# A change to a kernel

A Trainium2 kernel in raw Bass. Each change is traced through the code before it is run; then its result is given, and at the end why.

## The inputs

From the reference program:

~~~python
D_MODEL = 1024
BATCH = 1
SEQ = 256
DEPTH = 2
N_A = DEPTH // 2
N_B = DEPTH - N_A
CONV_WIDTH = 31
N_HEADS = 8
HEAD_DIM = 64
V_DIM = 2 * HEAD_DIM
QK_WIDTH = 2 * N_HEADS * HEAD_DIM
V_WIDTH = N_HEADS * V_DIM
N_BUCKETS = 32
MAX_DISTANCE = 128
Q_BLOCK = 128
N_EXPERTS = 16
N_GROUPS = 4
EXPERTS_PER_GROUP = N_EXPERTS // N_GROUPS
TOP_K = 2
D_EXPERT = 512
ALPHA = (2.0 * DEPTH) ** 0.25
BETA = (8.0 * DEPTH) ** -0.25
LN_EPS = 1e-5
DEPTH_2 = 1
ATTN_HEADS = 8
ATTN_KV_GROUPS = 2
IDX_HEADS = 4
IDX_DIM = 64
TOPK_MAX = 256
NUM_BUCKETS = 32
HGRN_HEADS = 4
HGRN_DIM = 128
HGRN_CHUNK = 64
CONV_W = 512
CONV_K = 3
D_FF = 4 * D_MODEL
ATTN_W = ATTN_HEADS * HEAD_DIM
KV_W = ATTN_KV_GROUPS * HEAD_DIM
HGRN_W = HGRN_HEADS * HGRN_DIM
N_BRANCH = 3
EPS = 1e-6
SPLITS = (ATTN_W, KV_W, KV_W,
          IDX_HEADS * IDX_DIM, IDX_DIM, IDX_HEADS,
          HGRN_W, HGRN_W, HGRN_W, HGRN_W,
          CONV_W, CONV_W, CONV_W,
          N_BRANCH * D_MODEL)
def setup_inputs(seed=0):
    out = dict(first_inputs(seed))
    for name, value in second_inputs(seed + 1).items():
        if name != "x":
            out[name + "_2"] = value
    return out
def setup_inputs(seed=0):
    import zlib
    import numpy as np
    out = dict(_drawn_inputs(seed))
    spreads = {}
    factors = {'b_subln_g': 2.743,
     'q_norm_g_2': 8.0,
     'k_norm_g_2': 8.0,
     'hgrn_norm_g_2': 8.0,
     'ln_mlp_g_2': 3.355}
    for name, (base, spread) in spreads.items():
        noise = np.random.default_rng([zlib.crc32(name.encode()), seed]).standard_normal(out[name].shape)
        drawn = base * np.exp(spread * noise) if base else spread * noise
        out[name] = __import__('jax').numpy.asarray(drawn.astype(out[name].dtype))
    for name, factor in factors.items():
        out[name] = (out[name] * factor).astype(out[name].dtype)
    return out
~~~

## The kernel

This version passes the check below. Parts that the changes do not touch are left out, as marked.

~~~python
from contextlib import ExitStack
import math
import concourse.bass as bass
from concourse import mybir
F32 = mybir.dt.float32
F32R = mybir.dt.float32r
I32 = mybir.dt.int32
ALU = mybir.AluOpType
ACT = mybir.ActivationFunctionType
AX = mybir.AxisListType.X
P = 128
D = 1024
T = 256
NT = T // P
KD = D // P
HALF = 512
RING = 3
# ... lines 18 to 25 stand in the diff
EXPERTS = 16
GROUPS = 4
PER_GROUP = EXPERTS // GROUPS
PAIRS = EXPERTS // 2
CAP = 64
ROUNDS = T // CAP
MOE_RING = (0, 1, 3, 4, 2, 5, 6, 7)
MOE_FIRST = ((0, 5, 6, 7, 1, 4, 2, 3), (4, 5, 6, 7, 0, 1, 2, 3))
ALPHA = (2.0 * LAYERS) ** 0.25
# ... lines 35 to 41 left out
HH = 4
# ... lines 43 to 47 left out
           6: ("gates", 5)}
C_AQ, C_AK, C_IQ, C_IK, C_HQ, C_HF, C_HI, C_HG, C_CB, C_CC, C_CH, C_GATES = (
    0, 512, 768, 1024, 1092, 1604, 2116, 2628, 3140, 3652, 4164, 4676)
IKW = C_HQ - C_IK
# ... lines 52 to 57 stand in the diff
        def sb(name, shape, dt=F32):
            return ctx.enter_context(nc.sbuf_tensor(name, shape, dt))
        sems = {}
        def sem(name):
            if name not in sems:
                sems[name] = ctx.enter_context(nc.semaphore(name))
            return sems[name]
        ring = sb("ring", [P, RING, BLK])
# ... lines 66 to 68 left out
        for i in range(2):
            with nc.sbuf_tensor(f"rows{i}", [P, 2, D], F32) as gains:
                rows.append(gains)
            mhT = sb(f"mhT{i}", [P, 2, 4, T])
            mhT_hi.append(mhT[:, 0, :, :])
            mhT_lo.append(mhT[:, 1, :, :])
        ident = sb("ident", [P, P])
        ones = sb("ones", [P, P])
        mean_w = sb("mean_w", [P, P])
        earlier = sb("earlier", [P, P])
# ... lines 79 to 85 stand in the diff
        eps_rms = sb("eps_rms", [P, 1])
        lam = sb("lam", [P, 8])
        subg = sb("subg", [P, VD])
        qg = sb("qg", [P, HD])
        kg = sb("kg", [P, HD])
        hng = sb("hng", [P, VD])
        tables = sb("tables", [33, 2 * HEADS])
        stats = sb("stats", [P, NT, 2, 6])
# ... lines 94 to 102 left out
        x_hi = sb("x_hi", [P, KD, T])
        x_lo = sb("x_lo", [P, KD, T])
        slots = [ring[:, i, :] for i in range(RING)] + [wslots[:, i, :] for i in range(2)]
        slots += [arena[:, i * BLK:(i + 1) * BLK] for i in range(3)]
        def carve(start):
            at = [start]
            def take(*shape):
                n = math.prod(shape)
                view = arena[:, at[0]:at[0] + n]
                at[0] += n
                assert at[0] <= ARENA, at[0]
                names = "abc"[:len(shape)]
                if len(shape) > 1:
                    view = view.rearrange(f"p ({' '.join(names)}) -> p {' '.join(names)}",
                                          **dict(zip(names, shape)))
                return view
# ... lines 119 to 140 stand in the diff
        sel_u = take(2, NT, P)
        sel_T = take(2, T)
        beats = take(NG, PER_GROUP, PER_GROUP)
        ties = take(NG, PER_GROUP, PER_GROUP)
        router_x = carve(take.at[0])(KD, T)
# ... lines 146 to 150 left out
        take = carve(0)
# ... lines 152 to 162 left out
        take = carve(0)
# ... lines 164 to 208 left out
        take = carve(0)
# ... lines 210 to 212 left out
        def tiny(*shape):
            n = math.prod(shape)
            v = small[:, at[0]:at[0] + n]
            at[0] += n
            assert at[0] <= small.shape[1], at[0]
            if len(shape) > 1:
                names = "abcd"[:len(shape)]
                v = v.rearrange(f"p ({' '.join(names)}) -> p {' '.join(names)}", **dict(zip(names, shape)))
            return v
# ... lines 222 to 243 left out
        qkms = tiny(NT, 10)
        qkstd = tiny(NT, 10)
        aneg = tiny(2, 2)
        asum = tiny(NT, HEADS)
        ainv = tiny(NT, HEADS)
        top8 = tiny(8)
        iws = tiny(NT, IDX_HEADS)
        hms = tiny(NT, HH)
# ... lines 252 to 257 stand in the diff
        banks = [ctx.enter_context(nc.psum_tensor(f"bank{i}", [P, HALF], F32)) for i in range(8)]
        bank_ready = [sem(f"bank{i}_ready") for i in range(8)]
        bank_free = [sem(f"bank{i}_free") for i in range(8)]
        uses, count = {}, [0] * 8
        def use(label, b):
            uses[label] = (b, count[b], 0)
            count[b] += 1
# ... lines 265 to 277 left out
        def bank(label):
            return banks[uses[label][0]]
        def claim(pe, label, i=0):
            if uses[label][1] or uses[label][2]:
                pe.wait_ge(bank_free[uses[label][0]], nth(label, i))
        def ready(eng, label, i=0):
            eng.wait_ge(bank_ready[uses[label][0]], nth(label, i) + 1)
        def freed(eng, label, i=0):
            eng.wait_ge(bank_free[uses[label][0]], nth(label, i) + 1)
        def full(ins, label):
            ins.then_inc(bank_ready[uses[label][0]], 1)
        def free(ins, label):
            ins.then_inc(bank_free[uses[label][0]], 1)
# ... lines 291 to 313 left out
        def use_scatter(l, u):
            for t in range(NT):
                for h in range(2):
                    use(("sc", l, u, t, h), 4 + h)
        lin = [0]
        def use_lin(label):
            use(label, lin[0] % 4)
# ... lines 321 to 342 stand in the diff
        use_transposes("ln0")
        use_moe(0)
        use_transposes("ln1")
        for n in range(KD):
            use_lin(("k", n))
        for n in range(KD):
            use_lin(("q", n))
        for half in range(2):
# ... lines 351 to 359 left out
        for half in range(2):
# ... lines 361 to 423 left out
        def add(label, src, cols, read, per=0, slot=None):
            if slot is None:
                slot = dense_n[0] % RING
                dense_n[0] += 1
            blocks[label] = dict(slot=slot, turn=slot_n[slot], before=held[slot], src=src, cols=cols, read=read, per=per)
            slot_n[slot] += 1
            held[slot] = (label, 0)
            order.append(label)
# ... lines 432 to 435 left out
        def wide(w, c0, n):
            return w[:, c0:c0 + n].rearrange("(k p) n -> p k n", p=P)
        def deep(w):
            return w.rearrange("(k p) n -> p k n", p=P)
# ... lines 440 to 446 stand in the diff
        def expert_rows(l, kind):
            return a[f"moe_w_{kind}"][l].rearrange("e (k p) n -> p e k n", p=P)
        def add_moe(l):
            for n, (kind, e) in enumerate(MOE_BLOCKS):
                read = ("y", l, e // 2, 1) if kind == "down" else (kind, l, e // 2)
                add((kind, l, e), expert_rows(l, kind)[:, e, :, :], D if kind == "down" else HALF, read,
# ... lines 453 to 456 left out
        for half in range(2):
            add(("k", half), wide(wkv, half * HALF, HALF), HALF, ("k", 4 * half + 3))
        for half in range(2):
            add(("q", half), wide(wq, half * HALF, HALF), HALF, ("q", 4 * half + 3))
        for half in range(2):
            add(("v", half), wide(wkv, D + half * HALF, HALF), HALF, ("v", half, NT - 1))
        for half in range(2):
# ... lines 464 to 472 left out
        for name, c0 in (("cc", C_CC), ("ch", C_CH), ("cb", C_CB)):
# ... lines 474 to 481 left out
        MLP_ORDER = [("mu", 0), ("mu", 1), ("md", 0), ("md", 1)]
        mlp_slots = [(dense_n[0] + m) % RING for m in (0, 1, 0, 2)]
        for (kind, j), where in zip(MLP_ORDER, mlp_slots):
# ... lines 485 to 496 left out
        def nth_split(label, i=0):
# ... lines 498 to 520 left out
        def low(eng, ops, label, hb, i=0):
            eng.wait_ge(hi_made[hb], nth_split(label, i) + 1)
            first, later = split_before[label]
            if hb == 0 and first is not None:
                eng.wait_ge(lo0_read, nth_split(label, i))
            elif first is not None:
                if isinstance(i, int) and i == 0:
                    multiplied(eng, *first)
                elif later is not None:
                    multiplied(eng, later, i - 1)
                else:
                    multiplied(eng, first[0], i)
            ops.tensor_tensor(part(w_lo, label, hb).bitcast(F32R), ring_half(label, hb), part(w_hi, label, hb),
                              ALU.subtract).then_inc(lo_made[hb], 1)
# ... lines 535 to 538 left out
        def landed(pe, label, i=0):
            b = blocks[label]
            pe.wait_ge(slot_landed[b["slot"]], 16 * (b["turn"] + 1) + 16 * b["per"] * i)
        def was_read(eng, label, i=0):
# ... lines 543 to 563 left out
        def _(sp):
# ... lines 565 to 576 left out
            def experts(l):
                first = [(MOE_BLOCKS[n][0], l, MOE_BLOCKS[n][1]) for n in MOE_FIRST[l]]
# ... lines 579 to 595 left out
                def over_loads(r, u, n):
                    for kind in ("gate", "up", "down"):
                        for half in range(2):
                            src = expert_rows(l, kind)[:, bass.ds(2 * u + half, 1), :, :].rearrange("p e k n -> p (e k) n")
                            sp.dma_start(over_block(kind, half), src).then_inc(sem(f"over_loads{l}"), 16)
# ... lines 601 to 615 left out
            def load_mlp(m, i):
                kind, j = MLP_ORDER[m]
                if kind == "mu":
                    src = wmu[:, :, bass.ds(i * 2 + j, 1), :].rearrange("p k j n -> p k (j n)")
                else:
                    src = wmd[:, bass.ds(i * 2 + j, 1), :, :].rearrange("p j k n -> p (j k) n")
# ... lines 622 to 634 left out
        def _(pool):
            g = nc.gpsimd
            g.memset(ident[:], 0.0).then_inc(sem("c0"), 1)
            g.memset(ones[:], 1.0).then_inc(sem("c0"), 1)
            g.memset(mean_w[:], 1.0 / D).then_inc(sem("consts"), 1)
            g.memset(eps_ln[:], LN_EPS).then_inc(sem("consts"), 1)
            g.memset(one1, 1.0).then_inc(sem("consts"), 1)
            g.memset(eps_rms[:], RMS_EPS).then_inc(sem("consts"), 1)
            pool.wait_ge(sem("c0"), 2)
            g.affine_select(out=ident[:], in_=ident[:], compare_op=ALU.not_equal, fill=1.0, base=0,
                            pattern=[[-1, P]], channel_multiplier=1).then_inc(sem("ident"), 1)
            def par(dst, src, name):
                pool.dma_start(dst, src).then_inc(sem(name), 16)
# ... lines 648 to 663 left out
            g.memset(hpad[:, :, 0:CONV - 1], 0.0).then_inc(sem("hpad0"), 1)
# ... lines 665 to 673 left out
            for n, b in enumerate(LEVELS):
                m = blockmask[:, n, :].rearrange("p (c b) -> p c b", b=b)
                src = ones[:].rearrange("p (c b) -> p c b", b=b)
# ... lines 677 to 695 left out
                    load_rows(n + 2)
            def load_rows(n):
                l = n // 2
                gsrc, bsrc = (a["ln_mix_g"], a["ln_mix_b"]) if n % 2 == 0 else (a["ln_ffn_g"], a["ln_ffn_b"])
# ... lines 700 to 711 stand in the diff
            for table in range(2):
                pool.dma_start(shifted[:, table, :].rearrange("p (h k) -> p h k", h=HEADS),
                               bass.AP(lines, table * HEADS * BIAS_LINE, [[1, P], [BIAS_LINE, HEADS], [1, T]]))\
                    .then_inc(sem("shifted"), 16)
            for q in range(4):
                freed(pool, ("bias", 1, q))
# ... lines 718 to 735 left out
            for label in ("ch", "cb", "hg", *[("gates", j) for j in range(6)], ("out", 0)):
                for hb in range(2):
                    low(pool, g, label, hb)
        @blk.scalar
        def _(act):
            s = nc.scalar
            def par(dst, src, name):
# ... lines 743 to 749 stand in the diff
                if gain is None:
                    return copy(dst, src)
                if shift is None:
                    return s.activation(dst, src, ACT.Copy, scale=pcol[:, gain + c:gain + c + 1])
                return s.activation(dst, src, ACT.Identity, scale=pcol[:, gain + c:gain + c + 1],
                                    bias=pcol[:, shift + c:shift + c + 1])
# ... lines 756 to 761 left out
            def high_T(name, gain=None, shift=None):
                for b in range(4):
                    ready(act, (name, b))
                    for c in (2 * b, 2 * b + 1):
                        last = scaled(x_hi[:, c, :].bitcast(F32R), bank((name, b))[:, c % 2 * T:c % 2 * T + T], c, gain,
                                      shift)
                    last.then_inc(sem("x_hi"), 1)
            def high(label, hb, i=0):
                if hb == 0:
                    landed(act, label, i)
                if splits[label] != (0, 0):
                    act.wait_ge(hi_read[hb], nth_split(label, i))
                copy(part(w_hi, label, hb).bitcast(F32R), ring_half(label, hb)).then_inc(hi_made[hb], 1)
            def highs(label, i=0):
                for hb in range(2):
                    high(label, hb, i)
            def std(n, eps):
# ... lines 779 to 862 stand in the diff
                def gathered(u, b):
                    ready(act, ("xg", l, u, b))
                    free(copy(xg[u % 2][:, 4 * b:4 * b + 4, :], bank(("xg", l, u, b))[:].rearrange("p (c n) -> p c n", c=4)),
                         ("xg", l, u, b))
# ... lines 867 to 880 left out
                def over_copies(r, u, n):
# ... lines 882 to 890 left out
                    s.activation(sg[:, 0, :], banks[0][:], ACT.Silu).then_inc(sem(f"over_copies{l}"), 1)
                    act.wait_ge(sem(f"over_products{l}"), 5 * n - 2)
                    copy(hxT[:, 0, :, :], banks[7][:].rearrange("p (j n) -> p j n", j=4)).then_inc(sem(f"over_copies{l}"), 1)
# ... lines 894 to 924 left out
            def weights(u):
# ... lines 926 to 928 left out
                for m in range(2):
                    s.activation(prob[:, u % 2, m, 0:n], logit[:, u % 2, m, 0:n], ACT.Exp,
                                 bias=dneg[:, u % 2, m:m + 1], accum_out=dsum[:, u % 2, m:m + 1])\
# ... lines 932 to 973 left out
            s.activation(qkstd, qkms, ACT.Sqrt, scale=1.0 / HD, bias=eps_rms[:]).then_inc(sem("qk_std"), 1)
# ... lines 975 to 996 left out
            s.activation(ez, ez, ACT.Exp, scale=-1.0).then_inc(sem("hz"), 1)
            act.wait_ge(sem("hz"), 2)
            s.activation(ez, ez, ACT.Ln, bias=one1[:]).then_inc(sem("hz"), 1)
            s.activation(kk, zf, ACT.Sigmoid, scale=-1.0).then_inc(sem("hk"), 1)
# ... lines 1001 to 1017 left out
            def weights2(qt, u):
# ... lines 1019 to 1021 left out
                for j in range(2):
                    s.activation(s2[:, u % 2, j, 0:n], s2[:, u % 2, j, 0:n], ACT.Exp,
                                 bias=aneg[:, u % 2, j:j + 1],
# ... lines 1025 to 1096 left out
        def _(pe):
            mm, tr = nc.tensor.matmul, nc.tensor.transpose
# ... lines 1099 to 1109 left out
            def split_product(label, units, w_moves, xh=x_hi, xl=x_lo, i=0, bias=None, start=True, stop=True,
                              between=None):
                rows_ = half_rows(label)
                for hb in range(2):
                    if hb and between is not None:
                        between()
                    pe.wait_ge(lo_made[hb], nth_split(label, i) + 1)
                    wide_ = dict(n=blocks[label]["cols"])
                    wh, wl = (part(w, label, hb).rearrange("p (k n) -> p k n", **wide_).bitcast(F32R) for w in (w_hi, w_lo))
                    for u, (use_, cols, xs, ws) in enumerate(units):
                        if hb == 0 and start:
                            claim(pe, use_, i)
                        for n, (x_, w_) in enumerate(((xh, wh), (xl, wh), (xh, wl))):
                            for k in range(rows_):
                                xk = x_[:, hb * rows_ + k, xs].bitcast(F32R)
                                wk = w_[:, k, ws]
                                still, moving = (xk, wk) if w_moves else (wk, xk)
                                last = mm(bank(use_)[:, 0:cols], still, moving, start=start and (hb, n, k) == (0, 0, 0),
                                          stop=stop and (hb, n, k) == (1, 2, rows_ - 1) and bias is None)
                            if n == 1 and u == len(units) - 1:
                                last.then_inc(hi_read[hb], 1)
                        if hb == 0 and u == len(units) - 1:
                            last.then_inc(lo0_read, 1)
                        if hb:
                            if bias is not None:
                                last = mm(bank(use_)[:, 0:cols], ones[0:1, :], bias, start=False, stop=True)
                            if blocks[label]["read"] != "md_read":
                                full(last, use_)
                            elif u == len(units) - 1:
                                last.then_inc(sem("md_read"), 1)
            def linear_tok(name, label, cols=HALF, bias=None, i=0, between=None):
                whole = name if isinstance(name, tuple) else (name,)
                split_product(label, [((*whole, t), cols, slice(t * P, (t + 1) * P), slice(0, cols)) for t in range(NT)],
                              True, i=i, bias=bias, between=between)
            def linear_T(name, label, n0=0):
                split_product(label, [((name, n0 + n), T, slice(0, T), slice(n * P, (n + 1) * P)) for n in range(4)],
                              False)
# ... lines 1147 to 1173 stand in the diff
                last = tr(bank("taps")[:, n * 124:(n + 1) * 124], wst[0:124, n, :], ident[0:124, 0:124])
            full(last, "taps")
            pe.wait_ge(sem("consts"), CONSTS)
            pe.wait_ge(sem("table_ahead"), 1)
# ... lines 1178 to 1227 stand in the diff
                have_T(name)
            def experts(l):
                n = f"ln{2 * l}"
                claim(pe, ("router", l))
                pe.wait_ge(sem("par_router"), 32)
                for t in range(NT):
                    for k in range(KD):
                        last = mm(bank(("router", l))[:, t * EXPERTS:(t + 1) * EXPERTS], router_x[:, k, t * P:(t + 1) * P],
# ... lines 1236 to 1524 left out
            def mlp(i, first=False, last_=False):
# ... lines 1526 to 1534 left out
                for j in range(2):
                    for t in range(NT):
                        freed(pe, ("mT", j, t), i)
                    split_product(("md", j), [(("md", t, h), HALF, slice(t * P, (t + 1) * P), slice(h * HALF, (h + 1) * HALF))
                                              for t in range(NT) for h in range(2)], True, mhT_hi[j], mhT_lo[j], i,
                                  start=first and j == 0, stop=last_ and j == 1,
                                  between=None if j else lambda: hidden_T(1))
# ... lines 1542 to 1546 left out
        def _(dve):
            v = nc.vector
            chain = [0]
            def link(ins):
                chain[0] += 1
                ins.then_inc(sem("dve_chain"), 1)
                dve.wait_ge(sem("dve_chain"), chain[0])
            def lows(label, i=0):
                for hb in range(2):
                    low(dve, v, label, hb, i)
# ... lines 1557 to 1565 left out
            def low_T(name, gain=None, shift=None):
                for b in range(4):
                    low_Ts[0] += 1
                    dve.wait_ge(sem("x_hi"), low_Ts[0])
# ... lines 1570 to 1582 left out
                    else:
                        for c in (2 * b, 2 * b + 1):
                            last = v.scalar_tensor_tensor(x_lo[:, c, :].bitcast(F32R),
                                                          bank((name, b))[:, c % 2 * T:c % 2 * T + T],
                                                          pcol[:, gain + c:gain + c + 1], x_hi[:, c, :],
                                                          ALU.mult, ALU.subtract)
                    free(last, (name, b))
            def bcast(x, *shape):
# ... lines 1591 to 1633 stand in the diff
            dve.wait_ge(sem("conv_over"), 1)
            lows(("pw2", 1))
            for half in range(2):
                for t in range(NT):
                    ready(dve, ("pw2", half, t))
                    r = res[:, t, half * HALF:(half + 1) * HALF]
                    free(v.tensor_tensor(r, r, bank(("pw2", half, t))[:], ALU.add), ("pw2", half, t))
            def layer_norm(n):
                for t in range(NT):
                    for h in range(2):
                        ins = v.bn_stats(stats[:, t, h, :], res[:, t, h * HALF:(h + 1) * HALF])
# ... lines 1645 to 1657 left out
            def experts(l):
# ... lines 1659 to 1716 left out
                def scattered(u):
                    for t in range(NT):
                        for h in range(2):
# ... lines 1720 to 1722 left out
                            if u == 0:
                                ins = v.scalar_tensor_tensor(res[:, t, cols], xtok[:, t, cols], ALPHA, b, ALU.mult, ALU.add)
                            else:
                                ins = v.tensor_tensor(res[:, t, cols], res[:, t, cols], b, ALU.add)
# ... lines 1727 to 1808 left out
            def difference(u):
# ... lines 1810 to 1817 left out
                v.scalar_tensor_tensor(diffp[:, u % 2, 0:n], prob[:, u % 2, 0, 0:n], dinv[:, u % 2, 0:1],
                                       prob[:, u % 2, 1, 0:n], ALU.mult, ALU.subtract).then_inc(sem("diffp"), 1)
# ... lines 1820 to 1880 left out
            for t in range(NT):
# ... lines 1882 to 1886 left out
                ins = v.tensor_reduce(qkms[:, t, 8:10], asq[:, 0:P].rearrange("p (h d) -> p h d", h=2), AX, ALU.add)
                if t == 0:
                    link(ins)
            ins.then_inc(sem("qk_ms"), 1)
# ... lines 1891 to 1893 left out
            for t in range(NT):
# ... lines 1895 to 1899 left out
                for twice in range(2):
                    ins = v.tensor_tensor(kd[:, t, :, twice * HD:(twice + 1) * HD], o, bcast(kg[:].unsqueeze(1), 2, HD),
                                          ALU.mult)
            ins.then_inc(sem("qk_norm"), 1)
# ... lines 1904 to 1919 left out
            for qt in range(NT):
# ... lines 1921 to 1925 left out
                for hh in range(1, IDX_HEADS):
                    ins = v.scalar_tensor_tensor(acc, relus[:, hh, 0:n], iws[:, qt, hh:hh + 1], acc, ALU.mult, ALU.add)
                    if hh < IDX_HEADS - 1:
                        link(ins)
                ins.then_inc(sem("isc"), 1)
# ... lines 1931 to 1946 left out
            for c in range(4):
                tap = [pcol[:, R_CW2 + j * 4 + c:R_CW2 + j * 4 + c + 1] for j in range(3)]
# ... lines 1949 to 1994 left out
            v.tensor_copy(mark, eps_ln[:]).then_inc(sem("hqk"), 1)
            def masked_in(n):
                for t in range(NT):
# ... lines 1998 to 2000 left out
                    src = bank(("lev", n, t))[:].rearrange("p (h t) -> p h t", h=HH)
                    free(v.tensor_tensor(attT[:, t] if n == 0 else masked, src, m, ALU.mult), ("lev", n, t))
                    freed(dve, ("lev", n, t))
                    if n:
                        ins = v.tensor_tensor(attT[:, t], attT[:, t], masked, ALU.add)
                        if n == len(LEVELS):
                            ins.then_inc(sem("att"), 1)
# ... lines 2008 to 2010 left out
            def decayed(n, b):
# ... lines 2012 to 2016 left out
                if b > CHUNK:
                    ins = v.tensor_copy(e_[:, :, half:], g_[:, :, half:])
                else:
                    ins = v.tensor_tensor(e_[:, :, half:], g_[:, :, half:], mid, ALU.subtract)
                ins.then_inc(sem("hdiff"), 1)
# ... lines 2022 to 2054 left out
            for br in range(3):
                for t in range(NT):
                    for h in range(2):
# ... lines 2058 to 2063 left out
                        if br:
                            freed(dve, ("branch", br, t, h))
                            ins = v.tensor_tensor(m, m, g_, ALU.add)
                            if (br, t, h) == (2, NT - 1, 1):
                                ins.then_inc(sem("mixed"), 1)
# ... lines 2069 to 2072 left out
            for h in range(2):
                if h:
                    low(dve, v, ("mu", 0), 0, 0)
                for t in range(NT):
# ... lines 2077 to 2079 left out
                    if h:
                        freed(dve, ("out", h, t))
                        v.tensor_copy(mark, eps_ln[:]).then_inc(sem("mixed_in"), 1)
# ... lines 2083 to 2112 left out
            for t in range(NT):
# ... lines 2114 to 2116 left out
                ins.then_inc(sem("result"), 1)
# ... lines 2118 to 2147 left out
~~~

## The check

Each version is built for the chip and then run in the instruction-level simulator with its race detector on. The run must end, and the outputs must be finite and agree with the reference within bounds. A version can fail by a data race, a semaphore race, a deadlock, NaN or inf, wrong values, a read of memory that it has not written, or a refusal by the build. The simulator fills memory that was never written with NaN and refuses most reads of bytes that still belong to an earlier tile.

## Change 1, to the kernel above

~~~diff
--- before.py
+++ after.py
@@ -18,8 +18,11 @@
 BLK = 4096
 LAYERS = 2
 CONV = 31
-DVE_CHUNKS = ((0, 1, 2, 3),)
-PE_CHUNKS = (4, 5, 6, 7)
+PE_CHUNKS = (5, 6, 7)
+DIAGS = 6
+TAPS_AHEAD = 10
+DVE_TAPS = 5 * CONV
+FOUR_DONE = 4 * CONV + CONV - TAPS_AHEAD
 HEADS = 8
 HD = 64
 VD = 128
@@ -52,6 +55,8 @@
 R_CLG, R_CLB, R_BDW, R_MIXG, R_MIXB, R_FFNG, R_FFNB, R_MIX2, R_MLP2, R_CW2 = (
     0, 8, 16, 24, 40, 56, 72, 88, 96, 104)
 R_ROWS = 116
+R_B1 = R_ROWS
+B1_ROWS = 16
 def program(nc, a, out):
     ctx = ExitStack()
     with ctx:
@@ -79,7 +84,7 @@
         iota = sb("iota", [P, CAP])
         lower_e = sb("lower_e", [P, PER_GROUP, PER_GROUP])
         first_g = sb("first_g", [P, GROUPS])
-        pcol = sb("pcol", [P, R_ROWS])
+        pcol = sb("pcol", [P, R_ROWS + B1_ROWS])
         rw = sb("rw", [P, KD, EXPERTS])
         rbias = sb("rbias", [P, EXPERTS])
         eps_ln = sb("eps_ln", [P, 1])
@@ -119,22 +124,21 @@
             take.at = at
             return take
         take = carve(0)
-        glu = take(NT, D)
-        gate_in = take(2, HALF)
-        b1row = take(2 * D)
-        diag = take(len(PE_CHUNKS), P)
+        sig = take(4, T)
+        diag = take(DIAGS, P)
         b2row = take(D)
         hpad = take(KD, CONV - 1 + T)
         conv = take(KD, T)
-        squares = carve(0)(KD, T)
+        squares = take(KD, T)
         cstd = take(2, T)
         wst = take(2, P)
         onehot = take(BIAS_LINE)
+        params = take(2, P)
+        wdw = take(CONV * KD)
+        take = carve(3 * BLK)
         line = take(BIAS_LINE)
         shifted = take(2, HEADS * T)
         reverse = take(P)
-        params = take(P)
-        wdw = take(CONV * KD)
         lamb = take(4, HD)
         NG = NT * GROUPS
         take = carve(3 * BLK)
@@ -252,6 +256,7 @@
         hstd = tiny(NT, HH)
         one1 = tiny(1)
         mark = tiny(1)
+        ahead = tiny(1)
         over_any = [sb(f"over_any{l}", [1, 1], I32) for l in range(LAYERS)]
         lines = nc.dram_tensor("bias_lines", (2 * HEADS, BIAS_LINE), F32, kind="Internal")
         biases = nc.dram_tensor("biases", (P, 2, HEADS * T), F32, kind="Internal")
@@ -321,22 +326,20 @@
             lin[0] += 1
         use_transposes("x")
         for half in range(2):
-            for kind in ("a", "g"):
-                for t in range(NT):
-                    use_lin(("pw1", kind, half, t))
-            if half == 0:
-                use("params", 6)
-                use("taps", 7)
-                use("line", 5)
-            for b in range(2):
-                use(("glu", half, b), 4 + b)
+            for b, kind in ((0, "a"), (4, "g")):
+                if (half, kind) == (0, "g"):
+                    use("params", 4)
+                    use("taps", 5)
+                    use("line", 6)
+                for n in range(4):
+                    use(("pw1", kind, half, n), b + n)
         for n, c in enumerate(PE_CHUNKS):
             use(("tap", c), 4 + n)
+        use("conv_mean", 0)
+        use("conv_var", 1)
         for table in range(2):
             for q in range(4):
                 use(("bias", table, q), 4 + q)
-        use_lin("conv_mean")
-        use_lin("conv_var")
         for half in range(2):
             for t in range(NT):
                 use_lin(("pw2", half, t))
@@ -440,7 +443,7 @@
         w1 = a["a_w_pw1"][0]
         for half in range(2):
             for k, kind in enumerate(("a", "g")):
-                add(("pw1", kind, half), wide(w1, k * D + half * HALF, HALF), HALF, ("pw1", kind, half, NT - 1))
+                add(("pw1", kind, half), wide(w1, k * D + half * HALF, HALF), HALF, ("pw1", kind, half, 3))
         for half in range(2):
             add(("pw2", half), wide(a["a_w_pw2"][0], half * HALF, HALF), HALF, ("pw2", half, NT - 1))
         MOE_BLOCKS = [(kind, 2 * u + half) for u in range(PAIRS) for kind in ("gate", "up", "down") for half in range(2)]
@@ -700,12 +703,6 @@
                 for k, src in enumerate((gsrc, bsrc)):
                     pool.dma_start(rows[n % 2][:, k, :], src[l:l + 1, :].broadcast_to([P, D]))\
                         .then_inc(sem(f"rows{n}"), 16)
-            for half in range(2):
-                for t in range(NT):
-                    freed(pool, ("pw1", "a", half, t))
-                    freed(pool, ("pw1", "g", half, t))
-                    x = glu[:, t, half * HALF:(half + 1) * HALF]
-                    g.tensor_tensor(x, x, gate_in[:, t, :], ALU.mult).then_inc(sem("glu"), 1)
             load_rows(0)
             load_rows(1)
             pool.wait_ge(sem("lines"), 16)
@@ -743,7 +740,6 @@
                 act.dma_start(dst, src).then_inc(sem(name), 16)
             def chunks(v):
                 return v.rearrange("l (c p) -> (l c) p", p=P)
-            par(b1row[0:1, :], a["a_b_pw1"], "par_b1")
             def copy(dst, src):
                 return s.activation(dst, src, ACT.Copy)
             def scaled(dst, src, c, gain, shift):
@@ -779,84 +775,90 @@
                 for t in range(NT):
                     act.wait_ge(sem(f"{n}_var"), t + 1)
                     s.activation(rstd[:, t, 0:1], mv[:, t, 1:2], ACT.Sqrt, bias=eps[:]).then_inc(sem(f"{n}_std"), 1)
-            high_T("x")
-            highs(("pw1", "a", 0))
             for r0, src in ((R_CLG, a["a_ln_g"]), (R_CLB, a["a_ln_b"]), (R_BDW, a["a_b_dw"]),
                             (R_MIXG, a["ln_mix_g"]), (R_MIXB, a["ln_mix_b"]), (R_FFNG, a["ln_ffn_g"]),
                             (R_FFNB, a["ln_ffn_b"]), (R_MIX2, a["ln_mix_g_2"]), (R_MLP2, a["ln_mlp_g_2"]),
                             (R_CW2, a["conv_w_2"][0])):
                 src = chunks(src)
-                par(params[r0:r0 + src.shape[0], :], src, "par_rows")
+                par(params[r0:r0 + src.shape[0], 0, :], src, "par_rows")
+            par(params[0:B1_ROWS, 1, :], chunks(a["a_b_pw1"]), "par_rows")
             taps = a["a_w_dw"][0].rearrange("j (c p) -> (j c) p", p=P)
             for n in range(2):
                 par(wst[0:124, n, :], taps[n * 124:(n + 1) * 124, :], "par_taps")
+            high_T("x")
+            highs(("pw1", "a", 0))
             highs(("pw1", "g", 0))
-            for half in range(2):
-                for t in range(NT):
-                    ready(act, ("pw1", "a", half, t))
-                    free(copy(glu[:, t, half * HALF:(half + 1) * HALF], bank(("pw1", "a", half, t))[:]),
-                         ("pw1", "a", half, t))
-                if half == 0:
-                    highs(("pw1", "a", 1))
-                for t in range(NT):
-                    ready(act, ("pw1", "g", half, t))
+            ready(act, "params")
+            free(copy(pcol[:], bank("params")[:, 0:R_ROWS + B1_ROWS]), "params")
+            ready(act, "taps")
+            free(copy(wdw[:], bank("taps")[:, 0:CONV * KD]), "taps")
+            ready(act, "line")
+            free(copy(line[0:2 * HEADS, :], bank("line")[0:2 * HEADS, :]), "line")
+            freed(act, "line")
+            act.dma_start(lines.ap(), line[0:2 * HEADS, :]).then_inc(sem("lines"), 16)
+            highs(("pw1", "a", 1))
+            freed(act, "params")
+            freed(act, "taps")
+            act.wait_ge(sem("ident"), 1)
+            def gate(half):
+                for n in range(4):
+                    c = R_B1 + KD + 4 * half + n
+                    ready(act, ("pw1", "g", half, n))
                     if half:
-                        act.wait_ge(sem("glu"), NT)
-                    free(s.activation(gate_in[:, t, :], bank(("pw1", "g", half, t))[:], ACT.Sigmoid),
-                         ("pw1", "g", half, t))
-                if half == 0:
-                    ready(act, "params")
-                    free(copy(pcol[:], bank("params")[:, 0:R_ROWS]), "params")
-                    ready(act, "taps")
-                    free(copy(wdw[:], bank("taps")[:, 0:CONV * KD]), "taps")
-                    ready(act, "line")
-                    free(copy(line[0:2 * HEADS, :], bank("line")[0:2 * HEADS, :]), "line")
-                    freed(act, "line")
-                    act.dma_start(lines.ap(), line[0:2 * HEADS, :]).then_inc(sem("lines"), 16)
-                    act.wait_ge(sem("hpad0"), 1)
-                    highs(("pw1", "g", 1))
-                for b in range(1 + half):
-                    ready(act, ("glu", half, b))
-                    for j in range(2):
-                        last = copy(hpad[:, 4 * half + 2 * b + j, CONV - 1:], bank(("glu", half, b))[:, j * T:(j + 1) * T])
-                    free(last, ("glu", half, b))
-            def diagonals(j, first=False):
-                for n, c in enumerate(PE_CHUNKS):
-                    if not first:
-                        act.wait_ge(sem(f"diag{n}_read"), j)
-                    s.activation(diag[:, n, :], ident[:], ACT.Copy, scale=wdw[:, bass.ds(j * KD + c, 1)])\
-                     .then_inc(sem(f"diag{n}"), 1)
-            freed(act, "taps")
-            freed(act, "params")
-            act.wait_ge(sem("ident"), 1)
-            diagonals(0, first=True)
-            with act.Fori(1, CONV) as j:
-                diagonals(j)
-            for c in PE_CHUNKS:
+                        freed(act, ("pw1", "a", 0, n))
+                    free(s.activation(sig[:, n, :], bank(("pw1", "g", half, n))[:, 0:T], ACT.Sigmoid,
+                                      bias=pcol[:, c:c + 1]), ("pw1", "g", half, n))
+            def diagonal(i):
+                k, j = i // CONV, i % CONV
+                c = PE_CHUNKS[k]
+                if i >= DIAGS:
+                    read = i - DIAGS
+                    if read % CONV == CONV - 1:
+                        ready(act, ("tap", PE_CHUNKS[read // CONV]))
+                    else:
+                        act.wait_ge(sem("diag_read"), read + 1 - read // CONV)
+                s.activation(diag[:, i % DIAGS, :], ident[:], ACT.Copy, scale=wdw[:, j * KD + c:j * KD + c + 1])\
+                 .then_inc(sem("diag"), 1)
+            def tapped(c):
                 ready(act, ("tap", c))
                 free(s.activation(conv[:, c, :], bank(("tap", c))[:, 0:T], ACT.Identity,
                                   bias=pcol[:, R_BDW + c:R_BDW + c + 1]), ("tap", c))
+            gate(0)
+            for i in range(DIAGS):
+                diagonal(i)
+            highs(("pw1", "g", 1))
+            high(("pw2", 0), 0)
+            gate(1)
+            for i in range(DIAGS, len(PE_CHUNKS) * CONV):
+                diagonal(i)
+                if i == 2 * DIAGS:
+                    high(("pw2", 0), 1)
+                if i % CONV == DIAGS and i > CONV:
+                    tapped(PE_CHUNKS[i // CONV - 1])
+            tapped(PE_CHUNKS[-1])
+            s.activation(ahead, eps_ln[:], ACT.Sqrt)
             def biases_by_query(table):
                 for q in range(4):
                     ready(act, ("bias", table, q))
                     free(copy(shifted[:, table, q * HALF:(q + 1) * HALF], bank(("bias", table, q))[:]),
                          ("bias", table, q))
-            highs(("pw2", 0))
-            freed(act, "conv_mean")
-            s.activation(squares, conv, ACT.Square).then_inc(sem("conv_sq"), 1)
-            biases_by_query(0)
+            for q in range(4):
+                act.wait_ge(sem("conv_centred"), q + 1)
+                s.activation(squares[:, 2 * q:2 * q + 2, :], conv[:, 2 * q:2 * q + 2, :], ACT.Square)\
+                 .then_inc(sem("conv_sq"), 1)
             ready(act, "conv_var")
             free(s.activation(cstd[:, 0, :], bank("conv_var")[:, 0:T], ACT.Sqrt, bias=eps_ln[:]), "conv_var")
-            act.wait_ge(sem("conv_normal"), 1)
-            for c in range(KD):
-                s.activation(conv[:, c, :], conv[:, c, :], ACT.Silu, scale=pcol[:, R_CLG + c:R_CLG + c + 1],
-                             bias=pcol[:, R_CLB + c:R_CLB + c + 1]).then_inc(sem("conv_silu"), 1)
-            for h in range(2):
-                act.wait_ge(sem("conv_silu"), KD // 2 * (h + 1))
-                c = slice(KD // 2 * h, KD // 2 * (h + 1))
+            for q in range(4):
+                act.wait_ge(sem("conv_normal"), q + 1)
+                for c in (2 * q, 2 * q + 1):
+                    s.activation(conv[:, c, :], conv[:, c, :], ACT.Silu, scale=pcol[:, R_CLG + c:R_CLG + c + 1],
+                                 bias=pcol[:, R_CLB + c:R_CLB + c + 1]).then_inc(sem("conv_silu"), 1)
+                act.wait_ge(sem("conv_silu"), 2 * q + 2)
+                c = slice(2 * q, 2 * q + 2)
                 copy(x_hi[:, c, :].bitcast(F32R), conv[:, c, :]).then_inc(sem("conv_hi"), 1)
+            biases_by_query(0)
+            highs(("pw2", 1))
             biases_by_query(1)
-            highs(("pw2", 1))
             def experts(l):
                 ready(act, ("router", l))
                 free(s.activation(aff, bank(("router", l))[:, 0:NT * EXPERTS], ACT.Sigmoid), ("router", l))
@@ -1147,27 +1149,17 @@
             pe.wait_ge(sem("ident"), 1)
             pe.wait_ge(sem("x_in"), 16)
             transposes("x", xtok)
-            def glu_T(half):
-                pe.wait_ge(sem("glu"), (half + 1) * NT)
-                for b in range(2):
-                    claim(pe, ("glu", half, b))
-                    for j in range(2):
-                        c = 4 * half + 2 * b + j
-                        for t in range(NT):
-                            last = tr(bank(("glu", half, b))[:, j * T + t * P:j * T + (t + 1) * P],
-                                      glu[:, t, c * P:(c + 1) * P], ident[:])
-                    full(last, ("glu", half, b))
             def pw1(kind, half):
-                c0 = (D if kind == "g" else 0) + half * HALF
-                linear_tok(("pw1", kind, half), ("pw1", kind, half), bias=b1row[0:1, c0:c0 + HALF])
+                split_product(("pw1", kind, half),
+                              [(("pw1", kind, half, n), T, slice(0, T), slice(n * P, (n + 1) * P)) for n in range(4)],
+                              False)
             have_T("x")
             pe.wait_ge(sem("c0"), 2)
-            pe.wait_ge(sem("par_b1"), 16)
             pw1("a", 0)
-            pw1("g", 0)
-            pe.wait_ge(sem("par_rows"), 16 * 10)
+            pe.wait_ge(sem("par_rows"), 16 * 11)
             claim(pe, "params")
-            full(tr(bank("params")[:, 0:R_ROWS], params[0:R_ROWS, :], ident[0:R_ROWS, 0:R_ROWS]), "params")
+            tr(bank("params")[:, 0:R_ROWS], params[0:R_ROWS, 0, :], ident[0:R_ROWS, 0:R_ROWS])
+            full(tr(bank("params")[:, R_B1:R_B1 + B1_ROWS], params[0:B1_ROWS, 1, :], ident[0:B1_ROWS, 0:B1_ROWS]), "params")
             pe.wait_ge(sem("par_taps"), 16 * 2)
             claim(pe, "taps")
             for n in range(2):
@@ -1178,50 +1170,53 @@
             pe.wait_ge(sem("par_tables"), 16 * 3)
             claim(pe, "line")
             full(mm(bank("line")[0:2 * HEADS, :], tables[:], onehot[0:33, :], start=True, stop=True), "line")
+            pw1("g", 0)
             pw1("a", 1)
-            glu_T(0)
             pw1("g", 1)
-            glu_T(1)
-            def taps(j, start=False, stop=False):
-                for n, c in enumerate(PE_CHUNKS):
-                    pe.wait_ge(sem(f"diag{n}"), j + 1)
-                    ins = mm(bank(("tap", c))[:, 0:T], diag[:, n, :], hpad[:, c, bass.ds(j, T)], start=start, stop=stop)
-                    if stop:
+            for k, c in enumerate(PE_CHUNKS):
+                freed(pe, ("pw1", "a", 1, c - 4))
+                claim(pe, ("tap", c))
+                for j in range(CONV):
+                    i = k * CONV + j
+                    pe.wait_ge(sem("diag"), i + 1)
+                    ins = mm(bank(("tap", c))[:, 0:T], diag[:, i % DIAGS, :], hpad[:, c, j:j + T], start=j == 0,
+                             stop=j == CONV - 1)
+                    if j == CONV - 1:
                         full(ins, ("tap", c))
                     else:
-                        ins.then_inc(sem(f"diag{n}_read"), 1)
-            for b in range(2):
-                freed(pe, ("glu", 1, b))
-            for c in PE_CHUNKS:
-                claim(pe, ("tap", c))
-            taps(0, start=True)
-            with pe.Fori(1, CONV - 1) as j:
-                taps(j)
-            taps(CONV - 1, stop=True)
-            for n, group in enumerate(DVE_CHUNKS):
-                pe.wait_ge(sem(f"conv{n}"), CONV * len(group))
-            for c in PE_CHUNKS:
-                freed(pe, ("tap", c))
-            def over_channels(name, src):
-                claim(pe, name)
-                for k in range(KD):
-                    last = mm(bank(name)[:, 0:T], mean_w[:], src[:, k, :], start=k == 0, stop=k == KD - 1)
-                full(last, name)
+                        ins.then_inc(sem("diag_read"), 1)
+            def over_channels(name, src, channels, first=False, last_=False):
+                for k in channels:
+                    ins = mm(bank(name)[:, 0:T], mean_w[:], src[:, k, :], start=first and k == channels[0],
+                             stop=last_ and k == channels[-1])
+                if last_:
+                    full(ins, name)
             def bias_lines(table):
                 for q in range(4):
                     claim(pe, ("bias", table, q))
                     full(mm(bank(("bias", table, q))[:], reverse, shifted[:, table, q * HALF:(q + 1) * HALF],
                             start=True, stop=True), ("bias", table, q))
-            over_channels("conv_mean", conv)
+            claim(pe, "conv_mean")
+            for c in (5, 6):
+                freed(pe, ("tap", c))
+            over_channels("conv_mean", conv, (5, 6), first=True)
+            pe.wait_ge(sem("conv_tap"), FOUR_DONE)
+            over_channels("conv_mean", conv, (0, 1, 2, 3))
+            freed(pe, ("tap", 7))
+            over_channels("conv_mean", conv, (7,))
+            pe.wait_ge(sem("conv_tap"), DVE_TAPS)
+            over_channels("conv_mean", conv, (4,), last_=True)
+            claim(pe, "conv_var")
+            for q in range(4):
+                pe.wait_ge(sem("conv_sq"), q + 1)
+                over_channels("conv_var", squares, (2 * q, 2 * q + 1), first=q == 0, last_=q == 3)
             pe.wait_ge(sem("reverse"), 2)
             pe.wait_ge(sem("shifted"), 32)
             bias_lines(0)
-            pe.wait_ge(sem("conv_sq"), 1)
-            over_channels("conv_var", squares)
+            pe.wait_ge(sem("conv_lo"), 2)
+            linear_tok(("pw2", 0), ("pw2", 0), between=lambda: pe.wait_ge(sem("conv_lo"), 4))
             bias_lines(1)
-            pe.wait_ge(sem("conv_lo"), 4)
-            for half in range(2):
-                linear_tok(("pw2", half), ("pw2", half))
+            linear_tok(("pw2", 1), ("pw2", 1))
             def norm_T(name):
                 pe.wait_ge(sem(f"{name}_xhat"), NT)
                 transposes(name, res)
@@ -1591,43 +1586,65 @@
                 return x.broadcast_to([P, *shape])
             v.memset(tables[32:33, :], MASKED).then_inc(sem("table_ahead"), 1)
             low_T("x")
-            for half in range(2):
-                for kind in ("a", "g"):
-                    lows(("pw1", kind, half))
-            ready(dve, ("glu", 0, 1))
+            for label in (("pw1", "a", 0), ("pw1", "g", 0), ("pw1", "a", 1)):
+                lows(label)
+            def glu(half, n):
+                c = 4 * half + n
+                ready(dve, ("pw1", "a", half, n))
+                freed(dve, ("pw1", "g", half, n))
+                free(v.scalar_tensor_tensor(hpad[:, c, CONV - 1:], bank(("pw1", "a", half, n))[:, 0:T],
+                                            pcol[:, R_B1 + c:R_B1 + c + 1], sig[:, n, :], ALU.add, ALU.mult),
+                     ("pw1", "a", half, n))
+            tapped, before = [0], {}
+            def tap(c, j):
+                if j == 0:
+                    freed(dve, ("pw1", "a", c // 4, c % 4))
+                    ins = v.tensor_scalar(conv[:, c, :], hpad[:, c, 0:T], wdw[:, c:c + 1], pcol[:, R_BDW + c:R_BDW + c + 1],
+                                          ALU.mult, ALU.add)
+                else:
+                    dve.wait_ge(sem("conv_tap"), before[c])
+                    ins = v.scalar_tensor_tensor(conv[:, c, :], hpad[:, c, j:j + T], wdw[:, j * KD + c:j * KD + c + 1],
+                                                 conv[:, c, :], ALU.mult, ALU.add)
+                ins.then_inc(sem("conv_tap"), 1)
+                tapped[0] += 1
+                before[c] = tapped[0]
             dve.wait_ge(sem("hpad0"), 1)
-            for j in range(2):
-                last = v.tensor_copy(hpad[:, 2 + j, CONV - 1:], bank(("glu", 0, 1))[:, j * T:(j + 1) * T])
-            free(last, ("glu", 0, 1))
-            freed(dve, "params")
-            freed(dve, "taps")
-            for n, group in enumerate(DVE_CHUNKS):
-                for b in range(2):
-                    freed(dve, ("glu", n, b))
-                for c in group:
-                    v.tensor_scalar(conv[:, c, :], hpad[:, c, 0:T], wdw[:, c:c + 1], pcol[:, R_BDW + c:R_BDW + c + 1],
-                                    ALU.mult, ALU.add).then_inc(sem(f"conv{n}"), 1)
-                with dve.Fori(1, CONV) as j:
-                    for k, c in enumerate(group):
-                        dve.wait_ge(sem(f"conv{n}"), (j - 1) * len(group) + k + 1)
-                        v.scalar_tensor_tensor(conv[:, c, :], hpad[:, c, bass.ds(j, T)], wdw[:, bass.ds(j * KD + c, 1)],
-                                               conv[:, c, :], ALU.mult, ALU.add).then_inc(sem(f"conv{n}"), 1)
-            lows(("pw2", 0))
+            for n in range(4):
+                glu(0, n)
+            for j in range(TAPS_AHEAD):
+                if j == 4:
+                    low(dve, v, ("pw1", "g", 1), 0)
+                if j == 6:
+                    low(dve, v, ("pw1", "g", 1), 1)
+                for c in range(4):
+                    tap(c, j)
+            for n in (1, 2, 3, 0):
+                glu(1, n)
+            for j in range(TAPS_AHEAD, CONV):
+                for c in range(4):
+                    tap(c, j)
+                tap(4, j - TAPS_AHEAD)
+            for j in range(CONV - TAPS_AHEAD, CONV):
+                tap(4, j)
             ready(dve, "conv_mean")
-            for n, group in enumerate(DVE_CHUNKS):
-                dve.wait_ge(sem(f"conv{n}"), CONV * len(group))
-            for c in PE_CHUNKS:
-                freed(dve, ("tap", c))
-            free(v.tensor_tensor(conv, conv, bcast(bank("conv_mean")[:, 0:T].unsqueeze(1), KD, T), ALU.subtract),
-                 "conv_mean")
+            for q in range(4):
+                x = conv[:, 2 * q:2 * q + 2, :]
+                ins = v.tensor_tensor(x, x, bcast(bank("conv_mean")[:, 0:T].unsqueeze(1), 2, T), ALU.subtract)
+                ins.then_inc(sem("conv_centred"), 1)
+            dve.wait_ge(sem("conv_centred"), 4)
+            free(v.tensor_copy(mark, eps_ln[:]), "conv_mean")
+            low(dve, v, ("pw2", 0), 0)
             freed(dve, "conv_var")
             link(v.reciprocal(cstd[:, 1, :], cstd[:, 0, :]))
-            v.tensor_tensor(conv, conv, bcast(cstd[:, 1:2, :], KD, T), ALU.mult).then_inc(sem("conv_normal"), 1)
-            for h in range(2):
-                dve.wait_ge(sem("conv_hi"), h + 1)
-                for c in (4 * h, 4 * h + 2):
-                    v.tensor_tensor(x_lo[:, c:c + 2, :].bitcast(F32R), conv[:, c:c + 2, :], x_hi[:, c:c + 2, :],
-                                    ALU.subtract).then_inc(sem("conv_lo"), 1)
+            for q in range(4):
+                x = conv[:, 2 * q:2 * q + 2, :]
+                v.tensor_tensor(x, x, bcast(cstd[:, 1:2, :], 2, T), ALU.mult).then_inc(sem("conv_normal"), 1)
+            low(dve, v, ("pw2", 0), 1)
+            for q in range(4):
+                dve.wait_ge(sem("conv_hi"), q + 1)
+                x = slice(2 * q, 2 * q + 2)
+                v.tensor_tensor(x_lo[:, x, :].bitcast(F32R), conv[:, x, :], x_hi[:, x, :], ALU.subtract)\
+                 .then_inc(sem("conv_lo"), 1)
             dve.wait_ge(sem("par_b2"), 16)
             v.scalar_tensor_tensor(res[:], xtok[:], ALPHA, bcast(b2row.unsqueeze(1), NT, D), ALU.mult, ALU.add)\
                 .then_inc(sem("conv_over"), 1)
~~~

### Trace

1. Hunks in order.
- Constants: PE channels become 5 to 7. New are DIAGS=6, TAPS_AHEAD=10, DVE_TAPS=155 and FOUR_DONE=145.
- `pcol` grows to 132 columns; 16 rows of pw1 bias go in through `params[...,1,:]`.
- Arena: `glu`, `gate_in` and `b1row` go; `sig` and a six-entry `diag` ring come; `line`, `shifted`, `reverse` and `lamb` start at 3*BLK. `ahead` joins `small`.
- PSUM: pw1 a on banks 0-3, g on 4-7; params/taps/line on 4/5/6; conv_mean/conv_var on 0/1.
- pw1's read label ends in 3. Pool loses its gating multiply.
- ACT: new order, `gate`, `diagonal`, `tapped`, quarter-wise norm.
- PE: pw1 channel-major, unrolled taps, split conv_mean, bias lines around pw2.
- DVE: `glu` into `hpad`, 155 unrolled taps, quarter-wise norm.

2. Does the arena overlap itself? `bank("line")[0:16,:]` has 512 columns and is copied whole to `line`, so BIAS_LINE is 512. First carve: sig 1024, diag 1792, b2row 2816, hpad 8*286 → 5104, conv 7152, squares 9200, cstd 9712, wst 9968, onehot 10480, params 10736, wdw 10984. This is below 12288. The second carve: line 12800, shifted 16896, reverse 17024, lamb 17280. The old one ended at 17640, so the ARENA assert holds. The size of `small` is in a left-out line; one column is added against it.

3. MoE temporaries begin at 12288: sel_u, sel_T, beats and ties reach 13568, `router_x` 15616. Old `shifted` began at 12784 and now begins at 12800, so almost the same bytes are shared. The waits on the bias stores, and those before MoE loads enter arena slots 5 to 7, are left out. conv_lo still totals 4, conv_silu 8 and conv_over 1, so a left-out wait on those keeps its meaning.

4. Bank order against PE order. Bank 4: params, g(0,0), g(1,0), tap 5, bias. Bank 5: taps, g(0,1), g(1,1), tap 6, bias. Bank 6: line, g, g, tap 7, bias. Bank 0: a, a, conv_mean, pw2. Bank 1: a, a, conv_var, pw2. PE runs params, taps and line before `pw1("g", 0)`, then a1, g1, taps, conv_mean, conv_var, bias 0, pw2 0, bias 1, pw2 1. Each bank matches its `use` order. The use_lin counter leaves at 4 instead of 14; later labels rotate by two banks, with claims counted per bank.

5. pw1 values: `w_moves` False makes a 128-column weight block stationary and x moving, giving [channel, 256 tokens]. Bias row c is for a, and R_B1+8+c for g, matching the 2048-wide bias in 16 chunks. PE waits 16*11 for ten plus one DMAs. The two params transposes write disjoint columns 0-115 and 116-131, and neither accumulates. The removed par_b1 wait guarded only `b1row`.

6. Deadlock in the first half? ACT runs highs a0 and g0, copies params/taps/line, then highs a1. PE does params after a0, needing only DMAs, ident and constants; g0 claims banks 4-6 after ACT's copies. DVE lows a0, g0, a1 need those highs and PE reads. PE a1 claims bank n from `glu(0,n)`, which needs `gate(0)`, which follows highs a1 on ACT and needs only g0 on PE. No cycle closes.

7. The second half: highs(g,1) needs hi_read 3 from a1. DVE lows g1 at j=4 and j=6, before any `glu(1)`. ACT's `high(("pw2",0),0)` waits hi_read[0] at 4, posted by PE's first half of g1, which needs only the j=4 low and bank frees from `gate(0)`. `gate(1)` needs g1 complete, fed by the j=6 low. `glu(1)` comes after both lows. The early high therefore blocks nobody.

8. `sig` reuse: `gate(1)` waits `freed(act, ("pw1", "a", 0, n))`, the completion of `glu(0,n)`. DVE reads sig after `freed(dve, ("pw1", "g", half, n))`. Its operands are one PSUM tensor, one SBUF tensor and a [P,1] scalar; the Trainium skill's PSUM page allows one PSUM tensor input.

9. Do readers of `hpad`, `pcol` and `wdw` see finished writes? `tap(c,0)` waits bank_free for its `glu`; PE waits `freed(pe, ("pw1", "a", 1, c - 4))`. The left pad is covered because DVE waited hpad0 before every `glu`. ACT waits its own params and taps frees before `gate(0)`, and DVE waits on gate's frees, so both tables are ordered.

10. Diagonal ring, i=6: read=0, wait diag_read 1. i=36: read=30 is the last of tap 5, which posts bank_ready, so `ready` is used. i=37: read=31, wait 31+1-1=31; PE posted 30 in the first chunk, and the 31st is that read. i=92: read=86, wait 87-2=85: 30+30+25, right. `tapped(5)` at i=37 and `tapped(6)` at i=68 need diagonals 30 and 61, already made. None can block.

11. DVE taps: 10*4=40, then 21 rounds of 5 give 145=FOUR_DONE, with channels 0-3 ending inside the last round; ten more give 155. `before[c]` waits on the previous tap of the channel, meeting the warning that DVE program order does not protect a read after a write. Channel 4 starts after `glu(1,0)`, with its own freed wait.

12. conv_mean: start at channel 5, stop at 4, all eight summed once, each after tap frees or conv_tap. DVE's subtract follows ready(conv_mean), which carries every conv write and the consts wait for eps_ln; ACT's `ahead` read follows `line`, also after consts. The conv_mean bank is freed by the mark copy after conv_centred 4.

13. Could the multiply overtake Square? `freed(dve, "conv_var")` follows PE's four conv_sq waits and the Sqrt. cstd is linked. Silu waits conv_normal q+1, the copy waits conv_silu 2q+2, and conv_lo q waits conv_hi q+1. PE's first half reads chunks 0-3 after conv_lo 2, and `between` waits 4 for chunks 4-7. ACT overwrites x_hi after g1 finished; DVE overwrites x_lo after observing g1's frees.

14. Tail: PE bias 0 needs only taps' frees and the pool's DMA. ACT then takes bias 0, highs(pw2,1) after pw2 0's reads, then bias 1. DVE's low of pw2 1 follows conv_over. Both lows of pw2 0 precede conv_lo on DVE and need highs issued during the diagonals. The pool lost waits only around its removed multiply; `load_rows` writes buffers that alias the much later mhT.

15. No printed line yields a fault. The riskiest access is the rewritten `sig`, closed by the freed wait on a0, followed by the interleaved weight splits, closed in step 7. Left-out arena-load waits and the size of `small` remain the exposure. The forecast is that the version passes.

Verdict before the run: it passes the check (chance of passing: 85 in 100).

### Result

The version passed the check.

## Why change 1 passed

A near version deadlocked:

~~~text
DeadlockException: Deadlock detected!
simulate(): machine quiescent with 49 timeline(s) still parked — deadlock:
  core 0 I-2576: parked on SemWait { wait: SyncWait { sync_type: semaphore, id: 108, ant_name: Some("bank0_free"), wait_mode: sem_ge_imm, wait_value: Some(3), wait_reg: None }, receive_overhead_ns: 29 }
[cut]
~~~

From that version to this one:

~~~diff
--- before.py
+++ after.py
@@ -257,4 +257,5 @@
         one1 = tiny(1)
         mark = tiny(1)
+        ahead = tiny(1)
         over_any = [sb(f"over_any{l}", [1, 1], I32) for l in range(LAYERS)]
         lines = nc.dram_tensor("bias_lines", (2 * HEADS, BIAS_LINE), F32, kind="Internal")
@@ -836,5 +837,5 @@
                     tapped(PE_CHUNKS[i // CONV - 1])
             tapped(PE_CHUNKS[-1])
-            s.activation(one1[:], one1[:], ACT.Sqrt).then_inc(sem("sqrt_ahead"), 1)
+            s.activation(ahead, eps_ln[:], ACT.Sqrt)
             def biases_by_query(table):
                 for q in range(4):
@@ -1631,4 +1632,6 @@
                 ins = v.tensor_tensor(x, x, bcast(bank("conv_mean")[:, 0:T].unsqueeze(1), 2, T), ALU.subtract)
                 ins.then_inc(sem("conv_centred"), 1)
+            dve.wait_ge(sem("conv_centred"), 4)
+            free(v.tensor_copy(mark, eps_ln[:]), "conv_mean")
             low(dve, v, ("pw2", 0), 0)
             freed(dve, "conv_var")
~~~

The change could most easily break at the handover of bank 0. `use("conv_mean", 0)` follows the two pw1 "a" uses, and `use_lin(("pw2", half, t))` gives `("pw2", 0, 0)` bank 0 again. PE's `claim` of that label waits on `bank_free` for every earlier use, so three increments: `glu(0, 0)`, `glu(1, 0)` and conv_mean's. In the passing version the four quarter subtracts each increment only `conv_centred`; then `dve.wait_ge(sem("conv_centred"), 4)` and `free(v.tensor_copy(mark, eps_ln[:]), "conv_mean")` post the third, after all four reads of the mean are complete.

The near version lacks those two lines, so bank 0 stays at two. Its message shows I-2576 parked on `bank0_free` at 3, likely the claim of `("pw2", 0, 0)`; the message names neither engine nor label, and the code of `nth` and the banks of `use_transposes("x")` are left out. Everything behind pw2 then stalls.

The rule comes from the code: each use of a bank that a later `claim` on it counts on must be freed exactly once, because `claim` counts frees. The free on the copy, which follows the four subtracts and the wait, itself means that the mean has been read. It is not the only order between those reads and pw2's matmuls: each Square waits on `conv_centred`, and PE waits for all four `conv_sq` before pw2. Dropping that wait alone is not run.

On a chip. No chip run of this version is shown, and a pass in the simulator leaves that open.

The trace in hindsight. Step 12 decided it with "The conv_mean bank is freed by the mark copy after conv_centred 4", and step 4 gave the order "Bank 0: a, a, conv_mean, pw2". Step 15 nevertheless ranked `sig` as riskiest.

Step 14 is false in "PE bias 0 needs only taps' frees and the pool's DMA": PE also waits `pe.wait_ge(sem("reverse"), 2)`, and bank 7's last use before bias is `("pw1", "g", 1, 3)`, freed by `gate(1)`, because the taps hold banks 4 to 6. No cycle follows.

The arena sums, 145, 155 and the diag_read counts recount correctly. Step 3's arena waits and the size of `small` rested on left-out lines; the pass settles the waits for the simulator only, and the size through the assert in `tiny`, which the build ran.

To carry over. When a PSUM reader is split into several instructions that signal another semaphore, check that the bank still gets exactly one free, posted after the last part has completed, before the next label on that bank claims it.
